# A change to a kernel

A Trainium2 kernel in raw Bass. Each change is traced through the code before it is run; then its result is given, and at the end why.

## The inputs

From the reference program:

~~~python
D_MODEL = 1024
BATCH = 1
SEQ = 512
DEPTH = 1
D_CONV = D_MODEL
CONV_WIDTH = 3
N_HEADS = 16
HEAD_DIM = 64
D_ATTN = N_HEADS * HEAD_DIM
ATTN_PATTERNS = ((128, 1), (512, 4), (2048, 16))
QB = 128
IN_COLS = 4 * D_CONV + 4 * D_ATTN + 2 * D_MODEL
EPS = 1e-6
NEG_INF = -1e30
FORCE_SCORE = 1e9
ROPE_THETA = 500000.0
Q_BLOCK = 128
A_HEADS = 8
A_KV_HEADS = 2
A_HEAD_DIM = 64
A_ROPE_DIM = A_HEAD_DIM // 4
CMP_LEN = 32
CMP_STRIDE = 16
CMP_HIDDEN = 256
SLC_LEN = 64
SLC_TOPK = 16
WINDOW = 512
A_WIDTH = A_HEADS * A_HEAD_DIM
A_KV_WIDTH = A_KV_HEADS * A_HEAD_DIM
B_HEADS = 8
Q_LORA = 256
KV_LORA = 128
B_NOPE = 64
B_ROPE = 32
B_V = 64
B_QK = B_NOPE + B_ROPE
B_WIDTH = B_HEADS * B_V
MIX_WIDTH = A_WIDTH + B_WIDTH
IN_SIZES = (A_WIDTH, A_KV_WIDTH, A_KV_WIDTH, A_KV_WIDTH, A_KV_WIDTH, A_KV_WIDTH, A_KV_WIDTH,
            3 * A_HEADS, Q_LORA, KV_LORA, B_ROPE)
IN_WIDTH = sum(IN_SIZES)
P_HEADS = 8
N_KEYS = 128
N_EXPERTS = N_KEYS * N_KEYS
P_KEY_DIM = 256
P_TOPK = 16
def setup_inputs(seed=0):
    out = dict(first_inputs(seed))
    for name, value in second_inputs(seed + 1).items():
        if name != "x":
            out[name + "_2"] = value
    return out
def setup_inputs(seed=0):
    import zlib
    import numpy as np
    out = dict(_drawn_inputs(seed))
    spreads = {}
    factors = {'norm_g': 3.433,
     'b_merge': 8.0,
     'norm1_gain_2': 3.031,
     'nsa_q_gain_2': 8.0,
     'nsa_kc_gain_2': 8.0,
     'nsa_ks_gain_2': 8.0,
     'nsa_kw_gain_2': 8.0,
     'mla_q_lora_gain_2': 5.789,
     'mla_kv_lora_gain_2': 5.125,
     'mla_q_gain_2': 6.065,
     'mla_k_gain_2': 5.643,
     'out_gain_a_2': 5.417,
     'out_gain_b_2': 5.332,
     'norm2_gain_2': 8.0,
     'peer_w_q_2': 5.375,
     'peer_sub_keys_2': 5.353,
     'peer_u_2': 5.925,
     'peer_v_2': 5.339}
    for name, (base, spread) in spreads.items():
        noise = np.random.default_rng([zlib.crc32(name.encode()), seed]).standard_normal(out[name].shape)
        drawn = base * np.exp(spread * noise) if base else spread * noise
        out[name] = __import__('jax').numpy.asarray(drawn.astype(out[name].dtype))
    for name, factor in factors.items():
        out[name] = (out[name] * factor).astype(out[name].dtype)
    return out
~~~

## The kernel

This version passes the check below. Parts that the changes do not touch are left out, as marked.

~~~python
from contextlib import ExitStack
import concourse.bass as bass
import numpy as np
from concourse import mybir
F32 = mybir.dt.float32
F32R = mybir.dt.float32r
I32 = mybir.dt.int32
U32 = mybir.dt.uint32
ALU = mybir.AluOpType
ACT = mybir.ActivationFunctionType
AX = mybir.AxisListType.X
P = 128
T = 512
TT = T // P
D = 1024
KC = D // P
EPS = 1e-6
NEG = -1e30
LOWEST = -3e38
J_A = 0
J_B = J_A + 64
J_C = J_B + 32
J_D = J_C + 8
J_E = J_D + 14
J_F = J_E + 8
# ... lines 26 to 34 left out
RING = 4
AHEAD = 2
N_CMP = 31
# ... lines 38 to 42 left out
QBANK = [(0, 0), (0, 128), (1, 0), (2, 0)]
# ... lines 44 to 46 left out
def _consts():
    parts, at = [], 0
    def put(name, a):
        nonlocal at
        a = np.asarray(a, np.float32)
        full = np.zeros((P, a.shape[1]), np.float32)
        full[: a.shape[0]] = a
        CONST[name] = (at, at + a.shape[1])
        at += a.shape[1]
        parts.append(full)
# ... lines 57 to 80 left out
    f_b[80:96] = inv_b
# ... lines 82 to 87 stand in the diff
    t = p[:, None, None] + P * np.arange(TT)[None, :, None]
    put("cmp_mask", np.where(end[None, None, :] <= t, 0.0, NEG).reshape(P, -1))
# ... lines 90 to 101 left out
N_GAIN = 121
class Job:
    def __init__(self, m, i=0, per=RING):
        assert per % RING == 0
        self.n = i * per + m
        self.turn = i * (per // RING) + m // RING
        self.slot = m % RING
        self.parts = (m, i, per)
    def ahead(self, by=AHEAD):
        m, i, per = self.parts
        return Job(m + by, i, per)
def two_layer_kernel(nc, tiles, x_t, consts, gains, alibi, positions, cmp_w1, cmp_w2, w_uq, w_ukv,
                     sub_keys, gates_dram, acts_dram, out):
    ctx = ExitStack()
    with ctx:
        def sem(name):
            return ctx.enter_context(nc.semaphore(name))
        KB = 1024
        base = nc.sbuf_base if isinstance(nc.sbuf_base, int) else 0
        base = (base + 63) // 64 * 64
        def at(name, place, shape, dt=F32):
            return nc.alloc_sbuf_tensor_at(name, shape, dt, offset=base + int(place))
# ... lines 124 to 127 left out
        res = at("res", 48 * KB, [P, KC, T])
        act_hi = at("act_hi", 64 * KB, [P, KC, T], F32R)
        act_lo = at("act_lo", 80 * KB, [P, KC, T], F32R)
# ... lines 131 to 142 left out
        neg_half = cols("neg_half", 64)
        ms = cols("ms", 64)
        rstd = cols("rstd", 64)
# ... lines 146 to 163 left out
        R = (place + 31) // 32 * 32
# ... lines 165 to 175 left out
        bias = at("bias", A0 + 26 * KB, [P, 2, T])
# ... lines 177 to 179 left out
        mg_hi = at("mg_hi", A0, [P, KC, T], F32R)
        mg_lo = at("mg_lo", A0 + 16 * KB, [P, KC, T], F32R)
        tg = at("tg", A0 + 32 * KB, [P, 2, T])
# ... lines 183 to 189 stand in the diff
        krg = at("krg", R + 38 * KB, [P, T])
# ... lines 191 to 214 left out
        probT2 = at("probT2", R + 60 * KB, [P, 2, TT, T])
# ... lines 216 to 222 stand in the diff
        ssb = at("ssb", R, [P, 16, P])
# ... lines 224 to 244 left out
        bank = [ctx.enter_context(nc.psum_tensor(f"bank{i}", [P, T], F32)) for i in range(8)]
        def k(name, rows=slice(0, P), cols=None):
            a, b = CONST[name]
            return con[rows, a:b] if cols is None else con[rows, a + cols.start:a + cols.stop]
        def g(name, j=0, rows=slice(0, P)):
# ... lines 250 to 256 stand in the diff
        job_done = sem("job_done")
# ... lines 258 to 263 stand in the diff
        scores_made, scores_masked, negmax_made = sem("scores_made"), sem("scores_masked"), sem("negmax_made")
        probs_exp, inv_made, probs_scaled = sem("probs_exp"), sem("inv_made"), sem("probs_scaled")
        probs_turned, turned_copied, heads_mixed = sem("probs_turned"), sem("turned_copied"), sem("heads_mixed")
        conv_step, zc_tanh, za_tanh = sem("conv_step"), sem("zc_tanh"), sem("za_tanh")
        yc_made, ya_made, ychi_made, yahi_made, y_split = (sem(s) for s in ("yc_made", "ya_made", "ychi_made", "yahi_made", "y_split"))
        merged, mghi_made, mg_split = sem("merged"), sem("mghi_made"), sem("mg_split")
        hg_made = sem("hg_made")
# ... lines 271 to 273 left out
        def S(name):
            if name not in NS:
                NS[name] = sem(name)
            return NS[name]
# ... lines 278 to 285 left out
        def multiply(pe, j, hi, lo, before=None):
            pe.wait_ge(lo_made, j.n + 1 + RING)
            pe.wait_ge(taken[j.slot], j.turn + 1)
            for kc in range(KC):
                w = slice(kc * P, (kc + 1) * P)
                wh, wl = whi[:, j.slot, w], wlo[:, j.slot, w]
                if before:
                    before(kc)
                pe.matmul(bank[j.slot][:, :], wh, hi[:, kc, :], start=(kc == 0), stop=False)
                pe.matmul(bank[j.slot][:, :], wh, lo[:, kc, :], start=False, stop=False)
                last = pe.matmul(bank[j.slot][:, :], wl, hi[:, kc, :], start=False, stop=(kc == KC - 1))
            last.then_inc(job_done, 1)
        def result_of(eng, j):
            eng.wait_ge(job_done, j.n + 1 + RING)
        def was_taken(eng, j):
            eng.wait_ge(taken[j.slot], j.turn + 2)
        PASSES = []
        for c in range(4):
            for grp in range(2):
                rows = slice(64 * grp, 64 * grp + 64)
                for b in range(2):
                    PASSES.append(dict(
                        q=qh[rows, c, :], k=ksw[rows, b, :], v=[vtb[:, b, kb, rows] for kb in range(TT)],
                        rows=rows, rq=(rq_a, 2 * c + grp), gate=(c + 4 * grp, 1 + b), first=(b == 0), last=False,
                        head=2 * c + grp if b else None, chunk=c, group=grp, opens=(b == 0 and grp == 0),
                        closes=(b == 1 and grp == 1)))
        for h in range(8):
            rows = slice(64 * (h % 2), 64 * (h % 2) + 64)
            PASSES.append(dict(
# ... lines 315 to 321 stand in the diff
        def pass_scores(pe, p):
            x = PASSES[p]
            if p:
                pe.wait_ge(S("p_masked"), 4 * p)
# ... lines 326 to 357 left out
        def pass_mix(pe, p):
            x = PASSES[p]
            rows = x["rows"]
            pe.wait_ge(S("p_copied"), 4 * p + 4)
            if x["opens"] and x["chunk"]:
                pe.wait_ge(S("o_taken"), x["chunk"])
            for kb in range(TT):
                last = pe.matmul(bank[6][rows, kb * P:T], x["v"][kb], probT2[:, p % 2, kb, kb * P:T],
                                 start=(x["first"] and kb == 0), stop=(x["last"] and kb == TT - 1))
            if x["head"] is not None:
                pe.wait_ge(S("c_copied"), x["head"] + 1)
                grp = x["group"]
                last = pe.matmul(bank[6][rows, :], vcs[0:N_CMP, 64 * grp:64 * grp + 64], cprobT[0:N_CMP, :],
                                 start=False, stop=True)
            last.then_inc(S("p_mixed"), 1)
# ... lines 373 to 401 left out
        def _(pool):
            pool.dma_start(con[:, :], consts).then_inc(const_landed, 16)
            pool.dma_start(gain[:, :], gains).then_inc(const_landed, 16)
# ... lines 405 to 440 stand in the diff
                    .then_inc(S(f"wg_landed{slot}"), 16)
# ... lines 442 to 456 left out
            with pool.Fori(0, GROUPS // 2 - 1) as g2:
                for slot in range(2):
                    pool.wait_ge(S("gated"), g2 * 16 + 8 * (slot + 1))
                    load_gates(g2 * 2 + (2 + slot), slot)
                    result_of(pool, Job(J_V + GJ * slot + GJ - 1, g2, 2 * GJ))
# ... lines 462 to 484 stand in the diff
                for qt in range(TT):
                    b, col = QBANK[qt]
                    pe.matmul(bank[4 + b][:, col:col + QW[qt]], qT[rows, qt * P:(qt + 1) * P],
                              kT[rows, 0:QW[qt]], start=True, stop=True).then_inc(scores_made, 1)
# ... lines 489 to 534 left out
            with pe.Fori(0, 4) as i:
                for m in range(8):
# ... lines 537 to 554 stand in the diff
                    last = pe.transpose(bank[4 + b][:, tt * P:(tt + 1) * P], vsw[:, b, tt * P:(tt + 1) * P], ident)
# ... lines 556 to 578 left out
            for kv in range(2):
                rows = slice(64 * kv, 64 * kv + 64)
                for half in range(2):
                    for l in range(CMP_LEN):
                        last = pe.matmul(bank[kv][:, 62 * half:62 * half + 62], w1s[rows, l, half * P:(half + 1) * P],
# ... lines 584 to 590 stand in the diff
                                     diag[:, 4 * (u % 2) + tt, :], start=True, stop=True)
                last.then_inc(row_made, 1)
            def rotate(r_, rows, w, x):
                if r_ >= 2:
                    pe.wait_ge(S("rot_used"), r_ - 1)
                pe.matmul(bank[4 + r_ % 2][rows, :], w, x, start=True, stop=True).then_inc(S("rot_made"), 1)
# ... lines 597 to 616 left out
            for grp in range(2):
                for half in range(2):
                    last = pe.matmul(bank[3][0:N_CMP, 64 + 64 * grp:128 + 64 * grp],
                                     hid[:, 2 + half, grp * N_CMP:(grp + 1) * N_CMP], w2s[:, 1, half, :],
                                     start=(half == 0), stop=(half == 1))
            last.then_inc(S("kc_made"), 1)
            pe.wait_ge(S("kc_copied"), 3)
            pe.matmul(bank[7][0:N_CMP, 96:98], kc_sq[:, :], halves, start=True, stop=True).then_inc(ssq_made, 1)
# ... lines 625 to 631 stand in the diff
            last.then_inc(row_made, 1)
            pe.wait_ge(S("kc_normed"), 1)
            pe.matmul(bank[3][:, 320:320 + N_CMP], k("rot64"), kcr[:, :], start=True, stop=True).then_inc(S("kc_rot"), 1)
# ... lines 635 to 651 left out
            def product_sums(p):
                pe.wait_ge(S("prod_taken"), p + 1)
# ... lines 654 to 660 stand in the diff
                    product_sums(p - 1)
# ... lines 662 to 676 left out
            for p in range(len(PASSES)):
                if p + 2 < len(PASSES):
                    pass_scores(pe, p + 2)
# ... lines 680 to 713 stand in the diff
                for hc in range(16):
                    last = pe.matmul(bank[4 + hc // 4][:, (hc % 4) * P:(hc % 4 + 1) * P],
# ... lines 716 to 722 stand in the diff
            for tt in range(TT):
# ... lines 724 to 751 left out
            with pe.Fori(0, GROUPS // 2) as g2:
                for slot in range(2):
                    for dc in range(KC):
                        def part_split(kc):
                            if dc == 0:
                                pe.wait_ge(S("h_split"), g2 * 16 + (8 * slot + kc + 1))
                        multiply(pe, Job(J_V + GJ * slot + dc, g2, 2 * GJ), h_hi[:, slot, :, :],
# ... lines 759 to 773 stand in the diff
# ... lines 774 to 823 left out
            with act.Fori(0, 4) as i:
                def J(m):
                    return Job(J_B + m, i, 8)
                for h in range(2):
# ... lines 828 to 835 left out
                    act.activation(tg[:, 1, :], bank[2][:, :], ACT.Tanh, scale=0.5,
                                   bias=half_b[:, bass.ds(i * 2 + h + 8, 1)]).then_inc(taken[2], 1)
                    act.wait_ge(merged, i * 2 + h + 1)
                    act.activation(mg_hi[:, bass.ds(i * 2 + h, 1), :], m1[:, :], ACT.Copy,
                                   scale=0.5).then_inc(mghi_made, 1)
            for m in range(8):
                make_hi(act, Job(J_C + m).ahead())
                was_taken(act, Job(J_C + m))
# ... lines 844 to 852 stand in the diff
                act.activation(dst, src, ACT.Square).then_inc(sm, 1)
            make_hi(act, Job(J_D).ahead())
            for j in range(2):
# ... lines 856 to 859 left out
                act.activation(rope[:, 2 * j, :], angle_abs[:, j, :], ACT.Sin, scale=-1.0,
                               bias=k("half_pi")).then_inc(S("rope_made"), 1)
            act.wait_ge(S("rope_made"), 6)
            for m in range(14):
                j = Job(J_D + m)
# ... lines 865 to 870 stand in the diff
                    copy(cqr[:, m, :], b[:, :], part)
                    square(sqc[:, m, :], b[:, :], tk)
# ... lines 873 to 897 left out
            square(kc_sq[:, :], bank[3][:, 0:N_CMP], S("kc_copied"))
            copy(vcs[0:N_CMP, :], bank[3][0:N_CMP, 64:192], S("kc_copied"))
            for p in range(20):
# ... lines 901 to 907 stand in the diff
# ... lines 908 to 932 left out
            def pass_copy(p):
# ... lines 934 to 941 left out
                if x["head"] is not None:
# ... lines 943 to 945 left out
                    copy(cprobT[0:N_CMP, :], bank[7][0:N_CMP, :], S("c_copied"))
            def pass_out(p):
                x = PASSES[p]
# ... lines 949 to 954 stand in the diff
                if p + 1 < len(PASSES):
                    pass_exp(p + 1)
# ... lines 957 to 966 stand in the diff
            for m in range(8):
# ... lines 968 to 973 stand in the diff
            for m in range(16):
                j = Job(J_F + m)
# ... lines 976 to 988 left out
            def scale_routes(tt):
# ... lines 990 to 992 left out
                for h in range(8):
                    act.activation(ssb[:, 2 * h:2 * h + 2, :],
                                   bank[4 + h // 2][:, (h % 2) * 256:(h % 2) * 256 + 256].rearrange("p (a n) -> p a n", a=2),
                                   ACT.Copy, scale=rstd[:, tt * 8 + h:tt * 8 + h + 1]).then_inc(S("routes_scaled"), 1)
            def copy_selection(tt):
                act.wait_ge(S("sel_turned"), tt + 1)
                copy(selT[:, :, tt * P:(tt + 1) * P], bank[4][:, 0:3 * P].rearrange("p (n t) -> p n t", n=3),
# ... lines 1000 to 1009 stand in the diff
# ... lines 1010 to 1069 left out
        def _(dve):
# ... lines 1071 to 1073 left out
            dve.sem_inc(mg_split, 1)
# ... lines 1075 to 1101 stand in the diff
                dve.memset(waited[:, e:e + 1], 0.0)
                for qt in range(TT):
                    b, col = QBANK[qt]
# ... lines 1105 to 1170 left out
            with dve.Fori(0, 4) as i:
                def J(m):
                    return Job(J_B + m, i, 8)
                for h in range(2):
# ... lines 1175 to 1191 left out
                    dve.scalar_tensor_tensor(out=mg_lo[:, chunk, :], in0=m1[:, :], scalar=0.5,
                                             in1=mg_hi[:, chunk, :].bitcast(F32), op0=ALU.mult,
                                             op1=ALU.subtract).then_inc(mg_split, 1)
            for m in range(8):
                make_lo(dve, Job(J_C + m).ahead())
                j = Job(J_C + m)
                result_of(dve, j)
# ... lines 1199 to 1229 stand in the diff
            def angles():
# ... lines 1231 to 1253 left out
            for m in range(14):
                make_lo(dve, Job(J_D + m).ahead())
                if m == 7:
                    for grp in range(2):
                        was_taken(dve, Job(J_D + 4 + grp))
                        src = kvc[:, grp, :]
                        src = bass.AP(tensor=src.tensor, offset=src.offset,
                                      ap=[list(src.ap[0]), [1, CMP_LEN], [CMP_STRIDE, N_CMP]])
                        pos = gain[:, GAIN["pos"]:GAIN["pos"] + CMP_LEN].unsqueeze(2).broadcast_to((P, CMP_LEN, N_CMP))
                        dve.tensor_tensor(kp[:, :, grp * N_CMP:(grp + 1) * N_CMP], src, pos, ALU.add)\
# ... lines 1264 to 1293 stand in the diff
            def apply_rope(r_, x, rows=slice(0, P), table=0):
# ... lines 1295 to 1300 left out
                dve.tensor_tensor(x, x, rope[rows, 2 * table, :], ALU.mult).then_inc(S("rope_half"), 1)
                dve.wait_ge(S("rope_half"), r_ + 1)
                dve.tensor_tensor(x, x, tmp, ALU.add).then_inc(S("roped"), 1)
            for c in range(4):
# ... lines 1305 to 1324 stand in the diff
            apply_rope(5, ksw[:, 1, :])
# ... lines 1326 to 1330 left out
            dve.tensor_tensor(kc_tmp[:, :], bank[3][:, 320:320 + N_CMP], at_ends(1), ALU.mult).then_inc(S("kc_step"), 1)
            dve.tensor_tensor(kcr[:, :], kcr[:, :], at_ends(0), ALU.mult).then_inc(S("kc_step"), 1)
            dve.wait_ge(S("kc_step"), 2)
            dve.tensor_tensor(kcr[:, :], kcr[:, :], kc_tmp[:, :], ALU.add).then_inc(S("kc_roped"), 1)
            r96 = slice(64, 96)
            dve.wait_ge(S("kr_squared"), 2)
# ... lines 1337 to 1347 stand in the diff
            for h in range(9):
# ... lines 1349 to 1355 stand in the diff
            causal, cmask = k("causal"), k("cmp_mask")
            def pass_mask(p):
                x, s3 = PASSES[p], 4 * (p % 3)
                for qt in range(TT):
                    b, col = QBANK[qt]
# ... lines 1361 to 1420 left out
            for p in range(len(PASSES)):
# ... lines 1422 to 1464 stand in the diff
            def then(ins):
                q[0] += 1
                ins.then_inc(step, 1)
                dve.wait_ge(step, q[0])
# ... lines 1469 to 1613 left out
    q, kc, vc, ks, vs, kw, vw, gt, cq, ckv, kr = (w2[:, cut[j]:cut[j + 1]] for j in range(11))
# ... lines 1615 to 1628 left out
    gains = np.zeros((P, N_GAIN), np.float32)
    def put(name, v):
        gains[:v.shape[0], GAIN[name]:GAIN[name] + v.shape[1]] = v
# ... lines 1632 to 1673 left out
~~~

## The check

Each version is built for the chip and then run in the instruction-level simulator with its race detector on. The run must end, and the outputs must be finite and agree with the reference within bounds. A version can fail by a data race, a semaphore race, a deadlock, NaN or inf, wrong values, a read of memory that it has not written, or a refusal by the build. The simulator fills memory that was never written with NaN and refuses most reads of bytes that still belong to an earlier tile. The race detector takes semaphore waits and drains, with what follows from them, as order. Queue order serves between TensorE's matmuls and transposes, except in the row-tile case below; on another engine it does not order a compute instruction's write after an earlier compute instruction's read, whatever the distance. It also counts as data races, when nothing orders them, two engines on one PSUM bank and 32-partition quadrant, reads included; two matmuls from different row tiles of one tiling mode into one bank and quadrant; and two Pool instructions in which different Q7 cores both read or both write the same 16 partitions, the cores being counted from each operand's start partition. A wait on an engine's compute instruction covers its earlier compute instructions. Most reads of SBUF or PSUM bytes last written under another tensor's name are refused, padding included.

## Change 1, to the kernel above

~~~diff
--- before.py
+++ after.py
@@ -82,6 +82,7 @@
     put("freq", np.stack([f_a, f_b], 1))
     put("valid", (p[:, None] >= CMP_LEN - 1))
     put("half_pi", np.full((P, 1), np.pi / 2))
+    put("eps", np.full((P, 1), EPS))
     delta = p[:, None] + (T - P) - np.arange(T)[None, :]
     put("causal", np.where(delta >= 0, 0.0, NEG))
     end = np.arange(N_CMP) * CMP_STRIDE + CMP_LEN - 1
@@ -183,7 +184,9 @@
         sq = at("sq", R, [P, KC, T])
         sq2 = at("sq2", R + 16 * KB, [P, KC, T])
         hg = at("hg", R + 32 * KB, [P, KC, T])
+        xn = at("xn", R, [P, KC, T])
         diag = at("diag", R + 86 * KB, [P, 8, P])
+        rrow = at("rrow", R + 86 * KB, [P, 2, T])
         w1s = at("w1s", R, [P, CMP_LEN, 256])
         cqr = at("cqr", R + 32 * KB, [P, 2, T])
         ckvr = at("ckvr", R + 36 * KB, [P, T])
@@ -216,7 +219,7 @@
         cprobT = at("cprobT", R + 76 * KB, [P, T])
         o_a = at("o_a", R + 33 * KB, [P, 4, T])
         o_b = at("o_b", R + 90 * KB, [P, 4, T])
-        sqo = at("sqo", R + 60 * KB, [P, 8, T])
+        sqo = at("sqo", R + 78 * KB, [P, 4, T])
         pq = at("pq", R + 32 * KB, [P, 16, T])
         sqf = at("sqf", R + 64 * KB, [P, 16, T])
         subk = at("subk", R + 16 * KB, [P, 16, P])
@@ -250,7 +253,7 @@
             a = GAIN[name] + j
             return gain[rows, a:a + 1]
         ident, ones = k("ident"), k("ones")
-        const_landed, x_landed = sem("const_landed"), sem("x_landed")
+        const_landed, x_landed = sem("const_landed"), [sem(f"x_landed{i}") for i in range(4)]
         raw_landed = [sem(f"raw_landed{i}") for i in range(RING)]
         hi_made = sem("hi_made")
         lo_made = sem("lo_made")
@@ -258,6 +261,7 @@
         taken = [sem(f"taken{i}") for i in range(RING)]
         setup_done, halfb_made = sem("setup_done"), sem("halfb_made")
         sq_made, ssq_made, ms_made, rstd_made = (sem(s) for s in ("sq_made", "ssq_made", "ms_made", "rstd_made"))
+        sums_made, roots_made, rrow_made = (sem(s) for s in ("sums_made", "roots_made", "rrow_made"))
         diag_made, row_made, normed, hi_act, lo_act = (sem(s) for s in ("diag_made", "row_made", "normed", "hi_act", "lo_act"))
         v_turned, vtok_copied = sem("v_turned"), sem("vtok_copied")
         bias_landed = [sem("bias_landed0"), sem("bias_landed1")]
@@ -315,7 +319,6 @@
                 q=mq[0:96, h, :], k=mk[0:96, h, :], v=[mv[:, kb, 64 * h:64 * h + 64] for kb in range(TT)],
                 rows=rows, rq=(rq_b, h), gate=None, first=True, last=True, head=None, chunk=4 + h // 2,
                 opens=(h % 2 == 0), closes=(h % 2 == 1)))
-        DIAG_O = 12 + 24 + 2 + 32
         def rq_col(x, tt):
             t, h = x["rq"]
             return t[:, tt * 8 + h:tt * 8 + h + 1]
@@ -405,36 +408,28 @@
             pool.memset(neg_half[:, :], -0.5).then_inc(setup_done, 1)
             pool.memset(prod[:, 0:2], 0.0).then_inc(setup_done, 1)
             pool.wait_ge(setup_done, 2)
-            pool.wait_ge(ms_made, 1)
-            pool.tensor_tensor(rstd[:, 0:4], ms[:, 0:4], neg_half[:, 0:4], ALU.pow).then_inc(rstd_made, 1)
             with pool.Fori(0, KC) as c:
                 for e in range(2):
                     pool.wait_ge(scores_masked, c * 8 + 1)
                     pool.dma_start(bias[:, e, :], alibi[bass.ds(c * 2 + e, 1), :, :]).then_inc(bias_landed[e], 16)
-            pool.wait_ge(ms_made, 2)
-            pool.tensor_tensor(rstd[:, 0:4], ms[:, 0:4], neg_half[:, 0:4], ALU.pow).then_inc(rstd_made, 1)
-            pool.wait_ge(ms_made, 3)
-            pool.tensor_tensor(rstd[:, 4:8], ms[:, 4:8], neg_half[:, 0:4], ALU.pow).then_inc(rstd_made, 1)
             def power(n_ms, n, rows=P, view=None):
                 pool.wait_ge(ms_made, n_ms)
                 view = view or (lambda t: t[0:rows, 0:n])
                 pool.tensor_tensor(view(rstd), view(ms), view(neg_half), ALU.pow).then_inc(rstd_made, 1)
-            pool.wait_ge(job_done, J_C + RING)
+            pool.wait_ge(job_done, J_C + 1 + RING)
             pool.dma_start(pos_i[:, :], positions.broadcast_to((P, T))).then_inc(S("pos_landed"), 16)
             pool.dma_start(w2s[:, :, :, :], cmp_w2).then_inc(S("w2_landed"), 16)
             pool.wait_ge(job_done, J_D + 1 + RING)
             pool.dma_start(w1s[:, :, :], cmp_w1).then_inc(S("w1_landed"), 16)
-            power(6, 14, view=lambda t: t[:, 0:64].rearrange("p (t n) -> p t n", t=TT)[:, :, 0:14])
-            power(7, 2, rows=N_CMP)
+            power(3, 14, view=lambda t: t[:, 0:64].rearrange("p (t n) -> p t n", t=TT)[:, :, 0:14])
+            power(4, 2, rows=N_CMP)
             pool.wait_ge(S("hidden_made"), 2)
             pool.dma_start(wuq[:, :, :], w_uq).then_inc(S("wuq_landed"), 16)
             pool.dma_start(wukv[:, :, :, :], w_ukv).then_inc(S("wukv_landed"), 16)
-            power(8, 64)
-            power(9, 8)
-            power(10, 4)
+            power(5, 64)
             pool.wait_ge(job_done, J_F + 1 + RING)
             pool.dma_start(subk[:, :, :], sub_keys).then_inc(S("subk_landed"), 16)
-            power(11, 32)
+            power(6, 32)
             def load_gates(grp, slot):
                 pool.dma_start(wg[:, slot, :, :, :].rearrange("p b j t -> p b (j t)"),
                                gates_dram[:, :, bass.ds(grp * GJ, GJ), :].rearrange("b p j t -> p b (j t)"))\
@@ -462,23 +457,16 @@
                     load_acts(g2 * 2 + (2 + slot), slot)
         @block.tensor
         def _(pe):
-            def sums_of_squares(b, col, squares, n=KC):
-                for tt in range(TT):
-                    for kc in range(n):
-                        last = pe.matmul(bank[b][:, col + tt:col + tt + 1], squares[:, kc, tt * P:(tt + 1) * P],
-                                         ones[:, 0:1], start=(kc == 0), stop=(kc == n - 1))
-                return last
-            def row_of(b, slot):
-                for tt in range(TT):
-                    last = pe.matmul(bank[b][:, tt * P:(tt + 1) * P], ones, diag[:, slot + tt, :],
-                                     start=True, stop=True)
-                return last
+            def add_squares(b, squares, first=False, last=False):
+                return pe.matmul(bank[b][:, :], ones, squares, start=first, stop=last)
+            def chunk_normed(before):
+                return lambda kc: pe.wait_ge(lo_act, before + kc + 1)
             pe.sem_inc(job_done, RING)
             pe.wait_ge(const_landed, 32)
-            pe.wait_ge(sq_made, KC)
-            sums_of_squares(4, 0, sq).then_inc(ssq_made, 1)
-            pe.wait_ge(diag_made, 4)
-            row_of(5, 0).then_inc(row_made, 1)
+            for kc in range(KC):
+                pe.wait_ge(sq_made, kc + 1)
+                last = add_squares(4, sq[:, kc, :], kc == 0, kc == KC - 1)
+            last.then_inc(sums_made, 1)
             pe.wait_ge(lo_act, KC)
             def scores(c, e):
                 rows = slice(64 * e, 64 * e + 64)
@@ -537,18 +525,17 @@
                     hi, lo = ((act_hi, act_lo), (yc_hi, yc_lo), (act_hi, act_lo), (ya_hi, ya_lo))[m % 4]
                     multiply(pe, Job(J_B + m, i, 8), hi, lo)
             pe.wait_ge(mg_split, KC + 1)
-            for m in range(8):
-                multiply(pe, Job(J_C + m), mg_hi, mg_lo)
-            pe.wait_ge(sq_made, KC + 2 * KC)
-            sums_of_squares(4, 0, sq)
-            sums_of_squares(4, 4, sq2).then_inc(ssq_made, 1)
-            pe.wait_ge(diag_made, 8)
-            row_of(5, 0).then_inc(row_made, 1)
-            pe.wait_ge(diag_made, 12)
-            row_of(6, 4).then_inc(row_made, 1)
-            pe.wait_ge(lo_act, 2 * KC)
+            for m in range(9):
+                if m < 8:
+                    multiply(pe, Job(J_C + m), mg_hi, mg_lo)
+                if m:
+                    pe.wait_ge(sq_made, KC + 2 * m)
+                    s1 = add_squares(4, sq[:, m - 1, :], m == 1, m == 8)
+                    s2 = add_squares(5, sq2[:, m - 1, :], m == 1, m == 8)
+            s1.then_inc(sums_made, 1)
+            s2.then_inc(sums_made, 1)
             for m in range(14):
-                multiply(pe, Job(J_D + m), act_hi, act_lo)
+                multiply(pe, Job(J_D + m), act_hi, act_lo, chunk_normed(KC) if m == 0 else None)
             for b in range(2):
                 was_taken(pe, Job(J_D + 8 + b))
                 for tt in range(TT):
@@ -584,7 +571,7 @@
                                          kp[rows, l, :], start=(l == 0), stop=(l == CMP_LEN - 1))
                 last.then_inc(S("hidden_made"), 1)
             def row_unit(u, b, rows):
-                pe.wait_ge(diag_made, 12 + 4 * (u + 1) + (2 if u >= 6 else 0))
+                pe.wait_ge(diag_made, 4 * (u + 1) + (2 if u >= 6 else 0))
                 n = rows.stop - rows.start
                 for tt in range(TT):
                     last = pe.matmul(bank[b][rows, tt * P:(tt + 1) * P], ones[:, 0:n],
@@ -625,7 +612,7 @@
             pe.wait_ge(S("kw_normed"), 2)
             rotate(4, all_, k("rot64"), ksw[:, 0, :])
             rotate(5, all_, k("rot64"), ksw[:, 1, :])
-            pe.wait_ge(diag_made, 38)
+            pe.wait_ge(diag_made, 26)
             for grp in range(2):
                 last = pe.matmul(bank[3][64 * grp:64 * grp + 64, 256:256 + N_CMP], ones[0:N_CMP, 0:64],
                                  diag[0:N_CMP, grp, 0:N_CMP], start=True, stop=True)
@@ -654,7 +641,7 @@
                 for tt in range(TT):
                     last = pe.matmul(bank[7][:, 128 + tt * 16 + p:129 + tt * 16 + p],
                                      sqb[0:96, p % 2, tt * P:(tt + 1) * P], ones[0:96, 0:1], start=True, stop=True)
-                last.then_inc(S("sums_made"), 1)
+                last.then_inc(S("mla_sums_made"), 1)
             for p in range(20):
                 product(p)
                 if 1 <= p <= 16:
@@ -680,34 +667,37 @@
                 pass_turn(pe, p)
                 if p:
                     pass_mix(pe, p - 1)
-            pass_mix(pe, len(PASSES) - 1)
-            pe.wait_ge(S("o_squared"), 8)
-            sums_of_squares(0, 0, sqo[:, 0:4, :], 4)
-            sums_of_squares(0, 4, sqo[:, 4:8, :], 4).then_inc(ssq_made, 1)
-            pe.wait_ge(diag_made, DIAG_O + 4)
-            row_of(4, 0).then_inc(row_made, 1)
-            pe.wait_ge(diag_made, DIAG_O + 8)
-            row_of(5, 4).then_inc(row_made, 1)
-            pe.wait_ge(lo_act, 3 * KC)
-            for m in range(8):
-                multiply(pe, Job(J_E + m), act_hi, act_lo)
-            pe.wait_ge(sq_made, 4 * KC)
-            sums_of_squares(4, 0, sq).then_inc(ssq_made, 1)
-            pe.wait_ge(diag_made, DIAG_O + 12)
-            row_of(5, 0).then_inc(row_made, 1)
-            pe.wait_ge(lo_act, 4 * KC)
+                if p == 18:
+                    pe.wait_ge(S("o_squared"), 4)
+                    for c in range(4):
+                        last = add_squares(7, sqo[:, c, :], c == 0, c == 3)
+                    last.then_inc(sums_made, 1)
+            pe.wait_ge(S("p_masked"), 4 * len(PASSES))
+            for c in range(4):
+                if c == 3:
+                    pass_mix(pe, len(PASSES) - 1)
+                pe.wait_ge(S("o_squared"), 5 + c)
+                last = add_squares(0, sqo[:, c, :], c == 0, c == 3)
+            last.then_inc(sums_made, 1)
+            for m in range(9):
+                if m < 8:
+                    if m == 0:
+                        pe.wait_ge(roots_made, 5)
+                    multiply(pe, Job(J_E + m), act_hi, act_lo, chunk_normed(2 * KC) if m == 0 else None)
+                if m:
+                    pe.wait_ge(sq_made, 3 * KC + m)
+                    last = add_squares(4, sq[:, m - 1, :], m == 1, m == 8)
+            last.then_inc(sums_made, 1)
             for m in range(16):
-                multiply(pe, Job(J_F + m), act_hi, act_lo)
+                multiply(pe, Job(J_F + m), act_hi, act_lo, chunk_normed(3 * KC) if m == 0 else None)
             def u_job(n):
                 multiply(pe, Job(J_U + n), act_hi, act_lo)
             u_job(0)
-            was_taken(pe, Job(J_F + 15))
+            pe.wait_ge(S("halves_added"), 8)
             for h in range(8):
                 for tt in range(TT):
-                    for half in range(2):
-                        last = pe.matmul(bank[7][:, tt * 8 + h:tt * 8 + h + 1],
-                                         sqf[:, 2 * h + half, tt * P:(tt + 1) * P], ones[:, 0:1],
-                                         start=(half == 0), stop=(half == 1))
+                    last = pe.matmul(bank[7][:, tt * 8 + h:tt * 8 + h + 1],
+                                     sqf[:, 2 * h, tt * P:(tt + 1) * P], ones[:, 0:1], start=True, stop=True)
             last.then_inc(ssq_made, 1)
             u_job(1)
             def routes(tt):
@@ -716,7 +706,7 @@
                                      pq[:, hc, tt * P:(tt + 1) * P], subk[:, hc, :], start=True, stop=True)
                 last.then_inc(S("routes_made"), 1)
             pe.wait_ge(S("subk_landed"), 16)
-            pe.wait_ge(ms_made, 11)
+            pe.wait_ge(ms_made, 6)
             routes(0)
             u_job(2)
             u_job(3)
@@ -759,15 +749,22 @@
                                  h_lo[:, slot, :, :], part_split)
         @block.scalar
         def _(act):
-            act.dma_start(res[:, :, :], x_t).then_inc(x_landed, 16)
+            for i in range(4):
+                act.dma_start(res[:, 2 * i:2 * i + 2, :], x_t[:, 2 * i:2 * i + 2, :]).then_inc(x_landed[i], 16)
             for b in range(RING):
                 act.sem_inc(taken[b], 1)
             act.sem_inc(turned_copied, 1)
-            act.wait_ge(x_landed, 16)
             for kc in range(KC):
+                act.wait_ge(x_landed[kc // 2], 16)
                 act.activation(sq[:, kc, :], res[:, kc, :], ACT.Square).then_inc(sq_made, 1)
             for m in range(AHEAD):
                 make_hi(act, Job(m))
+            def root(n, slot, b, width):
+                act.wait_ge(sums_made, n)
+                act.activation(rrow[:, slot, :], bank[b][:, :], ACT.Sqrt, scale=1.0 / width, bias=k("eps"))\
+                    .then_inc(roots_made, 1)
+            act.wait_ge(const_landed, 32)
+            root(1, 0, 4, D)
             for kc in range(KC):
                 act.wait_ge(normed, kc + 1)
                 act.activation(act_hi[:, kc, :], hg[:, kc, :], ACT.Copy).then_inc(hi_act, 1)
@@ -844,9 +841,12 @@
                 act.activation(sq[:, m, :], res[:, m, :], ACT.Square).then_inc(sq_made, 1)
                 act.wait_ge(hg_made, m + 1)
                 act.activation(sq2[:, m, :], hg[:, m, :], ACT.Square).then_inc(sq_made, 1)
+            root(2, 0, 4, D)
+            act.wait_ge(S("h1_mean"), 2)
+            act.activation(rrow[:, 1, :], rrow[:, 1, :], ACT.Sqrt).then_inc(roots_made, 1)
             for kc in range(KC):
                 act.wait_ge(normed, KC + kc + 1)
-                act.activation(act_hi[:, kc, :], hg[:, kc, :], ACT.Copy).then_inc(hi_act, 1)
+                act.activation(act_hi[:, kc, :], xn[:, kc, :], ACT.Copy).then_inc(hi_act, 1)
             def copy(dst, src, sm, scale=1.0):
                 act.activation(dst, src, ACT.Copy, scale=scale).then_inc(sm, 1)
             def square(dst, src, sm):
@@ -865,6 +865,8 @@
                 if m:
                     make_hi(act, j.ahead())
                 result_of(act, j)
+                if m == 0:
+                    act.wait_ge(S("h1_made"), KC)
                 b, tk = bank[j.slot], taken[j.slot]
                 part = S("part_copied")
                 if m < 2:
@@ -901,7 +903,7 @@
                 act.wait_ge(S("prod_made"), p + 1)
                 b = bank[p % 2]
                 if 2 <= p < 16:
-                    act.wait_ge(S("sums_made"), p - 1)
+                    act.wait_ge(S("mla_sums_made"), p - 1)
                 if p < 8:
                     copy(mq[0:96, p, :], b[0:96, :], S("prod_copied"), g("mq", 0, slice(0, 96)))
                     square(sqb[0:96, p % 2, :], b[0:96, :], S("prod_taken"))
@@ -949,6 +951,9 @@
                 if x["closes"]:
                     act.wait_ge(S("p_mixed"), p + 1)
                     c = x["chunk"]
+                    if c == 4:
+                        act.wait_ge(sums_made, 4)
+                    square(sqo[:, c % 4, :], bank[6][:, :], S("o_squared"))
                     copy(o_a[:, c, :] if c < 4 else o_b[:, c - 4, :], bank[6][:, :], S("o_taken"))
             pass_exp(0)
             for p in range(len(PASSES)):
@@ -957,10 +962,10 @@
                 if p >= 2:
                     pass_out(p - 2)
                 pass_copy(p)
+                if p == 19:
+                    root(4, 0, 7, 512)
             pass_out(len(PASSES) - 1)
-            act.wait_ge(S("o_taken"), 8)
-            for c in range(8):
-                square(sqo[:, c, :], o_a[:, c, :] if c < 4 else o_b[:, c - 4, :], S("o_squared"))
+            root(5, 1, 0, 512)
             for c in range(8):
                 act.wait_ge(normed, 2 * KC + c + 1)
                 copy(act_hi[:, c, :], o_a[:, c, :] if c < 4 else o_b[:, c - 4, :], hi_act)
@@ -968,6 +973,7 @@
                 make_hi(act, Job(J_E + m).ahead())
                 was_taken(act, Job(J_E + m))
                 square(sq[:, m, :], res[:, m, :], sq_made)
+            root(6, 0, 4, D)
             for c in range(8):
                 act.wait_ge(normed, 3 * KC + c + 1)
                 copy(act_hi[:, c, :], hg[:, c, :], hi_act)
@@ -1000,10 +1006,10 @@
                      S("sel_copied"))
             for slot in range(RING):
                 act.sem_inc(acts_stored[slot], 16)
-            act.wait_ge(ssq_made, 7)
+            act.wait_ge(ssq_made, 3)
             u_job(0)
             u_job(1)
-            act.wait_ge(rstd_made, 9)
+            act.wait_ge(rstd_made, 4)
             scale_routes(0)
             u_job(2)
             u_job(3)
@@ -1075,27 +1081,26 @@
             dve.wait_ge(const_landed, 32)
             dve.tensor_scalar(half_b[:, :], gain[:, GAIN["b_merge"]:GAIN["b_merge"] + 16], 0.5, None,
                               ALU.mult).then_inc(halfb_made, 1)
-            def make_ms(b, col, to, width, step):
-                dve.tensor_scalar(ms[:, to:to + 4], bank[b][:, col:col + 4], 1.0 / width, EPS,
-                                  ALU.mult, ALU.add).then_inc(ms_made, 1)
-            def diagonals(slot, col):
-                for tt in range(TT):
-                    dve.tensor_scalar(diag[:, slot + tt, :], ident, rstd[:, col + tt:col + tt + 1], None,
-                                      ALU.mult).then_inc(diag_made, 1)
-            dve.wait_ge(ssq_made, 1)
-            make_ms(4, 0, 0, D, 1)
+            def invert(n, slot):
+                dve.wait_ge(roots_made, n)
+                dve.reciprocal(rrow[:, slot, :], rrow[:, slot, :]).then_inc(rrow_made, 1)
+                dve.wait_ge(rrow_made, n)
+            def split_activations(src, gains, slot, before, first=0, stages=8):
+                for kc in range(first, first + stages + 1):
+                    if kc < first + stages:
+                        x, to = src(kc)
+                        dve.scalar_tensor_tensor(out=to, in0=x, scalar=g(gains, kc), in1=rrow[:, slot, :],
+                                                 op0=ALU.mult, op1=ALU.mult).then_inc(normed, 1)
+                    if kc > first:
+                        make_act_lo(src(kc - 1)[1], before, kc - 1)
+            def make_act_lo(x, before, kc):
+                dve.wait_ge(hi_act, before + kc + 1)
+                dve.tensor_tensor(act_lo[:, kc, :], x, act_hi[:, kc, :].bitcast(F32), ALU.subtract)\
+                    .then_inc(lo_act, 1)
             for m in range(AHEAD):
                 make_lo(dve, Job(m))
-            dve.wait_ge(rstd_made, 1)
-            diagonals(0, 0)
-            dve.wait_ge(row_made, 1)
-            for kc in range(KC):
-                dve.scalar_tensor_tensor(out=hg[:, kc, :], in0=res[:, kc, :], scalar=g("norm_g", kc),
-                                         in1=bank[5][:, :], op0=ALU.mult, op1=ALU.mult).then_inc(normed, 1)
-            for kc in range(KC):
-                dve.wait_ge(hi_act, kc + 1)
-                dve.tensor_tensor(act_lo[:, kc, :], hg[:, kc, :], act_hi[:, kc, :].bitcast(F32),
-                                  ALU.subtract).then_inc(lo_act, 1)
+            invert(1, 0)
+            split_activations(lambda kc: (res[:, kc, :], hg[:, kc, :]), "norm_g", 0, 0)
             def mask_scores(c, e):
                 dve.wait_ge(bias_landed[e], (c + 1) * 16)
                 dve.wait_ge(scores_made, c * 8 + 4 * e + 4)
@@ -1199,31 +1204,18 @@
                 dve.tensor_tensor(res[:, m, :], res[:, m, :], bank[j.slot][:, :], ALU.add).then_inc(taken[j.slot], 1)
                 was_taken(dve, j)
                 dve.tensor_scalar(hg[:, m, :], res[:, m, :], g("final_g", m), None, ALU.mult).then_inc(hg_made, 1)
-            dve.wait_ge(ssq_made, 2)
-            make_ms(4, 0, 0, D, 1)
-            dve.wait_ge(rstd_made, 2)
-            diagonals(0, 0)
-            step = sem("norm_step")
-            dve.tensor_tensor(ms[:, 8:12], rstd[:, 0:4], rstd[:, 0:4], ALU.mult).then_inc(step, 1)
-            dve.wait_ge(step, 1)
-            dve.tensor_tensor(ms[:, 4:8], ms[:, 8:12], bank[4][:, 4:8], ALU.mult).then_inc(step, 1)
-            dve.wait_ge(step, 2)
-            dve.tensor_scalar(ms[:, 4:8], ms[:, 4:8], 1.0 / D, EPS, ALU.mult, ALU.add).then_inc(ms_made, 1)
-            dve.wait_ge(rstd_made, 3)
-            dve.tensor_tensor(rstd[:, 8:12], rstd[:, 0:4], rstd[:, 4:8], ALU.mult).then_inc(step, 1)
-            dve.wait_ge(step, 3)
-            diagonals(4, 8)
-            dve.wait_ge(row_made, 2)
+            dve.wait_ge(sums_made, 3)
+            dve.tensor_scalar(rrow[:, 1, :], bank[4][:, :], EPS / D, EPS * EPS, ALU.mult, ALU.add).then_inc(S("h1_mean"), 1)
+            dve.wait_ge(S("h1_mean"), 1)
+            dve.scalar_tensor_tensor(out=rrow[:, 1, :], in0=bank[5][:, :], scalar=1.0 / D, in1=rrow[:, 1, :],
+                                     op0=ALU.mult, op1=ALU.add).then_inc(S("h1_mean"), 1)
+            dve.wait_ge(roots_made, 3)
+            dve.reciprocal(rrow[:, 1, :], rrow[:, 1, :]).then_inc(rrow_made, 1)
+            dve.wait_ge(rrow_made, 2)
+            split_activations(lambda kc: (hg[:, kc, :], xn[:, kc, :]), "norm1", 1, KC)
+            invert(3, 0)
             for kc in range(KC):
-                dve.tensor_tensor(res[:, kc, :], hg[:, kc, :], bank[5][:, :], ALU.mult).then_inc(step, 1)
-            dve.wait_ge(row_made, 3)
-            for kc in range(KC):
-                dve.scalar_tensor_tensor(out=hg[:, kc, :], in0=hg[:, kc, :], scalar=g("norm1", kc),
-                                         in1=bank[6][:, :], op0=ALU.mult, op1=ALU.mult).then_inc(normed, 1)
-            for kc in range(KC):
-                dve.wait_ge(hi_act, KC + kc + 1)
-                dve.tensor_tensor(act_lo[:, kc, :], hg[:, kc, :], act_hi[:, kc, :].bitcast(F32),
-                                  ALU.subtract).then_inc(lo_act, 1)
+                dve.tensor_tensor(res[:, kc, :], hg[:, kc, :], rrow[:, 0, :], ALU.mult).then_inc(S("h1_made"), 1)
             MAGIC = 1.5 * 2.0 ** 23
             TWO_PI = (6.28125, 0.0019350051879882812, 3.0198386e-07)
             v = S("angle_step")
@@ -1264,30 +1256,30 @@
                             .then_inc(S("kp_made"), 1)
             dve.wait_ge(S("gates_turned"), 1)
             dve.tensor_scalar(gate[:, :], bank[6][:, 0:TT * 24], 0.5, 0.5, ALU.mult, ALU.add).then_inc(S("gates_made"), 1)
-            dve.wait_ge(ssq_made, 3)
+            dve.wait_ge(ssq_made, 1)
             def by_tile(t, a, b):
                 return t.rearrange("p (t n) -> p t n", t=TT)[:, :, a:b]
             for a, b, width in ((0, 12, 64), (12, 13, 256), (13, 14, 128)):
                 dve.tensor_scalar(by_tile(ms[:, 0:64], a, b), by_tile(bank[7][:, 0:64], a, b), 1.0 / width, EPS,
                                   ALU.mult, ALU.add).then_inc(ms_made, 1)
-            dve.wait_ge(rstd_made, 4)
+            dve.wait_ge(rstd_made, 1)
             dve.tensor_scalar(by_tile(rq_a[:, :], 0, 8), by_tile(rstd[:, 0:64], 0, 8), SCALE_A, None,
                               ALU.mult).then_inc(S("rq_made"), 1)
             DCOL = [12, 13, 8, 9, 10, 11]
             def diag_unit(u, col, per=16):
                 if u >= 2:
-                    dve.wait_ge(row_made, 3 + u - 1 + (u > 6))
+                    dve.wait_ge(row_made, u - 1 + (u > 6))
                 for tt in range(TT):
                     dve.tensor_scalar(diag[:, 4 * (u % 2) + tt, :], ident, rstd[:, tt * per + col:tt * per + col + 1],
                                       None, ALU.mult).then_inc(diag_made, 1)
             diag_unit(0, 12)
             diag_unit(1, 13)
-            dve.wait_ge(row_made, 4)
+            dve.wait_ge(row_made, 1)
             for c in range(2):
                 dve.scalar_tensor_tensor(out=cqr[:, c, :], in0=cqr[:, c, :], scalar=g("cq", c), in1=bank[6][:, :],
                                          op0=ALU.mult, op1=ALU.mult).then_inc(S("latents"), 1)
             diag_unit(2, 8)
-            dve.wait_ge(row_made, 5)
+            dve.wait_ge(row_made, 2)
             dve.scalar_tensor_tensor(out=ckvr[:, :], in0=ckvr[:, :], scalar=g("ckv"), in1=bank[2][:, :],
                                      op0=ALU.mult, op1=ALU.mult).then_inc(S("latents"), 1)
             diag_unit(3, 9)
@@ -1305,20 +1297,20 @@
                 apply_rope(c, qh[:, c, :])
             diag_unit(4, 10)
             diag_unit(5, 11)
-            dve.wait_ge(row_made, 7)
+            dve.wait_ge(row_made, 4)
             dve.scalar_tensor_tensor(out=ksw[:, 0, :], in0=ksw[:, 0, :], scalar=g("ks"), in1=bank[6][:, :],
                                      op0=ALU.mult, op1=ALU.mult).then_inc(S("kw_normed"), 1)
-            dve.wait_ge(row_made, 9)
+            dve.wait_ge(row_made, 6)
             dve.scalar_tensor_tensor(out=ksw[:, 1, :], in0=ksw[:, 1, :], scalar=g("kw"), in1=bank[2][:, :],
                                      op0=ALU.mult, op1=ALU.mult).then_inc(S("kw_normed"), 1)
-            dve.wait_ge(ssq_made, 4)
+            dve.wait_ge(ssq_made, 2)
             dve.tensor_scalar(ms[0:N_CMP, 0:2], bank[7][0:N_CMP, 96:98], 1.0 / 64, EPS, ALU.mult, ALU.add)\
                 .then_inc(ms_made, 1)
-            dve.wait_ge(rstd_made, 5)
+            dve.wait_ge(rstd_made, 2)
             for grp in range(2):
                 dve.tensor_scalar(diag[0:N_CMP, grp, 0:N_CMP], k("ident", slice(0, N_CMP), slice(0, N_CMP)),
                                   rstd[0:N_CMP, grp:grp + 1], None, ALU.mult).then_inc(diag_made, 1)
-            dve.wait_ge(row_made, 10)
+            dve.wait_ge(row_made, 7)
             dve.scalar_tensor_tensor(out=kcr[:, :], in0=kcr[:, :], scalar=g("kc"), in1=bank[3][:, 256:256 + N_CMP],
                                      op0=ALU.mult, op1=ALU.mult).then_inc(S("kc_normed"), 1)
             apply_rope(4, ksw[:, 0, :])
@@ -1337,11 +1329,11 @@
             dve.tensor_scalar(krg[r96, :], krg[r96, :], g("mk", 0, r96), None, ALU.mult).then_inc(S("kr_scaled"), 1)
             dve.wait_ge(S("kr_scaled"), 1)
             apply_rope(6, krg[r96, :], r96, 1)
-            dve.wait_ge(S("sums_made"), 16)
+            dve.wait_ge(S("mla_sums_made"), 16)
             dve.tensor_scalar(ms[:, 0:64], bank[7][:, 128:192], 1.0 / 96, EPS, ALU.mult, ALU.add).then_inc(ms_made, 1)
             for h in range(8):
                 apply_rope(7 + h, mq[r96, h, :], r96, 1)
-            dve.wait_ge(rstd_made, 6)
+            dve.wait_ge(rstd_made, 3)
             dve.tensor_scalar(by_tile(rq_b[:, :], 0, 8), by_tile(rstd[:, 0:64], 0, 8), SCALE_B, None,
                               ALU.mult).then_inc(S("rq_made"), 1)
             dve.wait_ge(S("kr_spread"), 1)
@@ -1349,7 +1341,7 @@
                 if h < 8:
                     diag_unit(6 + h, 8 + h)
                 if h:
-                    dve.wait_ge(row_made, 10 + h)
+                    dve.wait_ge(row_made, 7 + h)
                     dve.tensor_tensor(mk[0:96, h - 1, :], mk[0:96, h - 1, :], bank[2 + (h - 1) % 2][0:96, :], ALU.mult)\
                         .then_inc(S("mk_normed"), 1)
             dve.wait_ge(S("rq_made"), 2)
@@ -1422,43 +1414,36 @@
                 pass_scale(p)
                 if p + 2 < len(PASSES):
                     pass_mask(p + 2)
-            dve.wait_ge(ssq_made, 5)
-            dve.tensor_scalar(ms[:, 0:8], bank[0][:, 0:8], 1.0 / 512, EPS, ALU.mult, ALU.add).then_inc(ms_made, 1)
-            dve.wait_ge(rstd_made, 7)
-            diagonals(0, 0)
-            diagonals(4, 4)
-            for c in range(8):
-                dve.wait_ge(row_made, 19 + c // 4)
-                x = o_a[:, c, :] if c < 4 else o_b[:, c - 4, :]
-                dve.scalar_tensor_tensor(out=x, in0=x, scalar=g("out", c), in1=bank[4 + c // 4][:, :],
-                                         op0=ALU.mult, op1=ALU.mult).then_inc(normed, 1)
-            for c in range(8):
-                dve.wait_ge(hi_act, 2 * KC + c + 1)
-                dve.tensor_tensor(act_lo[:, c, :], o_a[:, c, :] if c < 4 else o_b[:, c - 4, :],
-                                  act_hi[:, c, :].bitcast(F32), ALU.subtract).then_inc(lo_act, 1)
+                if p == 21:
+                    invert(4, 0)
+                    for c in range(4):
+                        dve.scalar_tensor_tensor(out=o_a[:, c, :], in0=o_a[:, c, :], scalar=g("out", c),
+                                                 in1=rrow[:, 0, :], op0=ALU.mult, op1=ALU.mult).then_inc(normed, 1)
+            for c in range(4):
+                make_act_lo(o_a[:, c, :], 2 * KC, c)
+            invert(5, 1)
+            split_activations(lambda kc: (o_b[:, kc - 4, :], o_b[:, kc - 4, :]), "out", 1, 2 * KC, 4, 4)
             for m in range(8):
                 j = Job(J_E + m)
                 make_lo(dve, j.ahead())
                 result_of(dve, j)
                 dve.tensor_tensor(res[:, m, :], res[:, m, :], bank[j.slot][:, :], ALU.add).then_inc(taken[j.slot], 1)
-            dve.wait_ge(ssq_made, 6)
-            make_ms(4, 0, 0, D, 1)
-            dve.wait_ge(rstd_made, 8)
-            diagonals(0, 0)
-            dve.wait_ge(row_made, 21)
-            for c in range(KC):
-                dve.scalar_tensor_tensor(out=hg[:, c, :], in0=res[:, c, :], scalar=g("norm2", c), in1=bank[5][:, :],
-                                         op0=ALU.mult, op1=ALU.mult).then_inc(normed, 1)
-            for c in range(KC):
-                dve.wait_ge(hi_act, 3 * KC + c + 1)
-                dve.tensor_tensor(act_lo[:, c, :], hg[:, c, :], act_hi[:, c, :].bitcast(F32),
-                                  ALU.subtract).then_inc(lo_act, 1)
+            def add_halves(h):
+                was_taken(dve, Job(J_F + 2 * h + 1))
+                was_taken(dve, Job(J_F + 2 * h))
+                dve.tensor_tensor(sqf[:, 2 * h, :], sqf[:, 2 * h, :], sqf[:, 2 * h + 1, :], ALU.add)\
+                    .then_inc(S("halves_added"), 1)
+            invert(6, 0)
+            split_activations(lambda kc: (res[:, kc, :], hg[:, kc, :]), "norm2", 0, 3 * KC)
             for m in range(16):
                 make_lo(dve, Job(J_F + m).ahead())
+                if m % 2 and m > 2:
+                    add_halves((m - 3) // 2)
             def u_job(n):
                 make_lo(dve, Job(J_U + n).ahead())
+            add_halves(7)
             u_job(0)
-            dve.wait_ge(ssq_made, 7)
+            dve.wait_ge(ssq_made, 3)
             dve.tensor_scalar(ms[:, 0:32], bank[7][:, 0:32], 1.0 / 256, EPS, ALU.mult, ALU.add).then_inc(ms_made, 1)
             q = [0]
             step = S("route_step")
~~~

### Trace

1. Inventory, in the diff's order.
 - Constants: new column "eps".
 - Buffers: `xn` at R (over `sq`), `rrow` at R+86 KB, 2 x 2 KB (over `diag`), `sqo` moved to R+78 KB with 4 chunks.
 - Semaphores: `x_landed` becomes four; `sums_made`, `roots_made`, `rrow_made` are new; the old string-named one becomes "mla_sums_made". `DIAG_O` goes.
 - Pool: five `pow` calls removed, `power` counts become 3, 4, 5, 6; the wait before `pos_i` moves to J_C+1.
 - PE: `add_squares` into banks 4, 4/5, 7, 0 and 4; `chunk_normed` waits inside `multiply`; `halves_added` replaces `was_taken`.
 - ACT: split load of `res`, `root`, one Sqrt on `rrow[:, 1, :]`, `h1_made` wait, squares taken from bank 6.
 - DVE: `invert`, `split_activations`, the h1 mean arithmetic, `add_halves`, renumbered `row_made`, `ssq_made`, `rstd_made`.

2. "eps" is one [P, 1] column used as `bias=k("eps")`, in the same form as "half_pi". ACT has `act.wait_ge(const_landed, 32)` ahead of the first `root`. An ACTIVATE computes func(scale*in + bias), so sqrt(sum/width + EPS) is what comes out.

3. Are the `res` pieces all landed before DVE reads them? ACT waits `x_landed[kc // 2]` for kc 0 to 7, which covers all four; DVE's first printed read of `res` follows `roots_made` 1, an ACT instruction after those waits. Lines 1071 to 1073 are left out and are not guessed at.

4. First norm. PE: kc 0 starts bank 4, kc 7 stops it, `sums_made` = 1. ACT roots bank 4 to `rrow[:, 0, :]`, `roots_made` = 1. DVE inverts, `rrow_made` = 1 and waits for it, then writes `hg[0]`, `hg[1]`, and so on. `make_act_lo(.., 0, 0)` waits `hi_act` 1, which ACT raises after `normed` 1, so the read of `hg[0]` is ordered. PE reuses bank 4 for scores only after `lo_act` 8, which follows ACT's read through `roots_made`. Clean.

5. J_C loop on PE. m = 0: job only. m = 1: job 1, then wait `sq_made` 8 + 2, chunk 0 into banks 4 and 5 with start. m = 8: no job, wait 24, chunk 7 with stop. Could it stall? Chunk m-1 needs ACT's `was_taken(J_C+m-1)` and `hg_made` m, which need job m-1, already issued. ACT raises `sq_made` twice per chunk after 8 from the first norm, total 24. No cycle. Then `s1.then_inc(sums_made, 1)` gives 2 and `s2.then_inc(sums_made, 1)` gives 3.

6. What do the two readers do next? ACT: `root(2, 0, 4, D)` waits `sums_made` >= 2 and reads `bank[4][:, :]`, all 128 partitions. DVE: `dve.wait_ge(sums_made, 3)` and then `dve.tensor_scalar(rrow[:, 1, :], bank[4][:, :], ...)`, also all of bank 4. Is there any order between those two reads?
 - ACT before DVE would need DVE to wait on `roots_made` 2 or something later on ACT. DVE's only `roots_made` wait nearby is `dve.wait_ge(roots_made, 3)`, placed after the reads of banks 4 and 5.
 - DVE before ACT would need ACT to wait on `h1_mean` first. `act.wait_ge(S("h1_mean"), 2)` stands after `root(2, ...)`.
 - ACT's last wait on DVE ahead of the root is `hg_made` 8, earlier than DVE's read. DVE's last waits ahead of its read are `was_taken(dve, j)`, raised by DVE itself on `taken`, and `sums_made` 3, raised by PE after ACT's last square but not after ACT's root.
 So the reads are concurrent in the order relation: one PE group ends and both engines start on bank 4 almost together. The Trainium skill's PSUM page states that ScalarE-read with VectorE-read on one bank and quadrant raises PSUM_COLLISION, and the check counts reads as conflicts.

7. Did the old code have this? There, only DVE read bank 4 at this point (`make_ms(4, 0, ...)` and the later multiply with `bank[4][:, 4:8]`), so the second reader is new. DVE's read of bank 5 against ACT's root of bank 4 is harmless, a different bank.

8. The arithmetic of h1: bank 4 * EPS/D + EPS*EPS, plus bank 5/D, is sum(hg^2)/D + EPS*(sum/D + EPS). Its inverse root equals the product of the two norms' factors, so the values are meant right. `roots_made` goes to 3, `rrow_made` to 2, then `invert(3, 0)` to 3: consistent.

9. `xn` over `sq`: DVE writes `xn` after `roots_made` 3, behind PE's last read of `sq` through `sums_made`. ACT now reads `xn` under its own name. ACT's wait on `h1_made` 8 comes before it writes `cqr` at R+32 KB, over `hg`. `diag_unit(0, 12)` overwrites `rrow` after `ssq_made` and `rstd_made` waits that lie behind ACT's `h1_made` wait.

10. Passes. p = 15 closes chunk 3; ACT squares it at its p = 17, PE sums into bank 7 at p = 18 after `o_squared` 4, giving `sums_made` 4. Chunk 4 closes at p = 17, and ACT's square into `sqo[:, 0]` waits `sums_made` 4. DVE inverts at p = 21, ACT roots at 19: no cycle. Other tenants of R+78 to 86 KB stand in lines left out.

11. End of passes: bank 0 is summed after all masks, `sums_made` 5, ACT roots it, and `pe.wait_ge(roots_made, 5)` protects bank 0 before J_E 0. Norm2: `sq_made` 24 + m, `sums_made` 6, root of bank 4 by ACT alone. `sqf` (R+64 to 96 KB) covers `rrow`, but ACT writes it after job J_F 0, which needs every `lo_act`.

12. `add_halves`: m = 3 handles 0, m = 15 handles 6, then 7; `halves_added` reaches 8 before PE reads. `ssq_made` counts 1, 2, 3 match the three remaining raisers.

13. Weighing: step 6 stands alone, is independent of schedule as an order relation, and comes in the middle of the program before any later doubt. Nothing printed suggests a build refusal or stall ahead of it. The forecast is a data race on PSUM bank 4 between ACT's `root(2, 0, 4, D)` and DVE's h1 mean.

Verdict before the run: it fails with a data race (chance of passing: 5 in 100).

### Result

The version failed with a data race.

~~~text
PsumBankConflict: PSUM bank conflict (core 0): DVE READ(bank4) and the earlier Activation READ(bank4) both use PSUM bank 4, partitions 0-31, and nothing orders them: the earlier instruction is Activation instruction #368 and engine DVE is only synchronized with Activation instructions through #367.
Prior Instruction I-6232 : ACT Activation wait:S[sums_made]>=2 out=[dt.float32@rrow_100_set:[[1024, 128], [1, 512]]] in=[dt.float32@bank4_set:[[512, 128], [1, 512]], dt.float32@con_55_set+550:[[1187, 128], [1, 1]], 0.0009765625, 0] func=ActivationFunctionType.Sqrt  update:S[roots_made]++1
Current Instruction I-8224 : DVE TensorScalarPtr wait:S[sums_made]>=3 out=[dt.float32@rrow_100_set+512:[[1024, 128], [1, 512]]] in=[dt.float32@bank4_set:[[512, 128], [1, 512]], 0.0000000009765625, 0.000000000001] op0=AluOpType.mult reverse0=False op1=AluOpType.add reverse1=False apply_transpose=False is_tensor_scalar_addr=False is_scalar_tensor_tensor=False is_tensor_tensor_scan=False negate_second_output=False  update:S[h1_mean]++1
~~~

## Trying a fix

Step 6 found this fault: Activation instruction #368 is its `root(2, 0, 4, D)`, I-8224 its DVE `tensor_scalar`, and coverage through #367 stops just short. DVE must also wait for `roots_made` 2 before reading bank 4, while `sums_made` 3 stays for bank 5.

~~~diff
--- before.py
+++ after.py
@@ -1206,4 +1206,5 @@
                 dve.tensor_scalar(hg[:, m, :], res[:, m, :], g("final_g", m), None, ALU.mult).then_inc(hg_made, 1)
             dve.wait_ge(sums_made, 3)
+            dve.wait_ge(roots_made, 2)
             dve.tensor_scalar(rrow[:, 1, :], bank[4][:, :], EPS / D, EPS * EPS, ALU.mult, ALU.add).then_inc(S("h1_mean"), 1)
             dve.wait_ge(S("h1_mean"), 1)
~~~

`roots_made` 2 is raised by ACT's read of bank 4 itself, so DVE's read then follows it. That root needs only `sums_made` 2 from PE and nothing from `h1_mean`, so no cycle arises and no count changes. The other new sums have a single reader each. What remains is a second fault hidden behind this stop, most likely over the moved `sqo` or `rrow`, whose neighbours stand partly in left-out lines; passing is still the likelier outcome. Chance of passing: 77 in 100.

The patched version passed the check.

The run confirms that the missing edge stood between the two bank 4 reads, and that no second fault lay behind it in the check; the patched version was not run on a chip. The patch cures the fault. DVE's `h1_mean` arithmetic now starts only after ACT's root. A wait on `h1_mean` 1 ahead of `root(2, 0, 4, D)` would have ordered the reads the other way.

## Why change 1 failed

The rule is in the check's text: two engines on one PSUM bank and 32-partition quadrant conflict, reads included. Before the change DVE alone read the bank here, so its wait on PE was enough.

The results of a run on a chip can be wrong too (none was made): the Trainium skill's PSUM page reports that overlapping ScalarE and VectorE reads mostly return wrong data. Here the waits open one 512-column matmul apart.

The trace in hindsight. Step 6 decided it and holds: it named both readers, their thresholds and the absence of an edge either way. Step 7 rightly found the second reader new.

Recounts agree: `sq_made` waits of 10 to 24, `sums_made` 1 to 6, `roots_made` 1 to 6, chunk 3 closing at p = 15 and chunk 4 at p = 17, `halves_added` 8.

Steps 3 and 10 left points open on lines not printed. The patched version keeps those parts and passed, so no failure of the check lay there.

To carry over. When a change gives a PSUM bank and quadrant a second reading engine, look for an order between the two reads, by a wait of one on the other or by a chain of waits through other engines; waits of both on the matmul that filled the bank do not order their reads.
